# A change to a kernel

A Trainium2 kernel in Tile. Each change is traced through the code before it is run; then its result is given, and at the end why.

## The inputs

From the reference program:

~~~python
D_MODEL = 1024
BATCH = 1
SEQ = 256
DEPTH = 2
HEAD_DIM = 64
GDN_WIDTH = 3 * D_MODEL // 8
CONV_WIDTH = D_MODEL // 4
FOX_WIDTH = D_MODEL - GDN_WIDTH - CONV_WIDTH
MIX_WIDTH = GDN_WIDTH + CONV_WIDTH + FOX_WIDTH
GDN_HEADS = GDN_WIDTH // HEAD_DIM
FOX_HEADS = FOX_WIDTH // HEAD_DIM
GDN_SHORT_CONV = 4
GDN_CHUNK = 64
CONV_KERNEL = 31
FOX_BLOCK = 128
FFN_DENSE = ((8 * D_MODEL // 3 + 127) // 128) * 128
N_EXPERTS = 8
TOP_K = 2
FFN_EXPERT = 7 * D_MODEL // 2
MOE_BLOCK = 128
N_DENSE = (DEPTH + 1) // 2
N_MOE = DEPTH // 2
DEEPNORM_ALPHA = (2 * DEPTH) ** 0.25
DEEPNORM_BETA = (8 * DEPTH) ** -0.25
LN_EPS = 1e-5
NORM_EPS = 1e-6
IN_SIZES = (GDN_WIDTH, GDN_WIDTH, GDN_WIDTH, GDN_HEADS, GDN_HEADS, GDN_WIDTH,
            2 * CONV_WIDTH,
            FOX_WIDTH, FOX_WIDTH, FOX_WIDTH, FOX_HEADS)
IN_COLS = sum(IN_SIZES)
CHUNK = 64
WINDOW = 128
WIN_CHUNKS = WINDOW // CHUNK
BAND = (WIN_CHUNKS + 1) * CHUNK
ATTN_WIDTH = D_MODEL // 2
LRU_WIDTH = D_MODEL
def setup_inputs(seed=0):
    out = dict(first_inputs(seed))
    for name, value in second_inputs(seed + 1).items():
        if name != "x":
            out[name + "_2"] = value
    return out
def setup_inputs(seed=0):
    import zlib
    import numpy as np
    out = dict(_drawn_inputs(seed))
    spreads = {}
    factors = {'gdn_norm_w': 3.478,
     'cnv_dw_b': 3.565,
     'cnv_ln_g': 3.551,
     'cnv_ln_b': 7.442,
     'gate_bias_2': 3.543,
     'attn_sinks_2': 23.894,
     'lru_ba_2': 8.0,
     'lru_bx_2': 4.388,
     'mem_norm_2': 8.0,
     'conv_b_2': 2.873,
     'ffn2_norm_2': 4.315}
    for name, (base, spread) in spreads.items():
        noise = np.random.default_rng([zlib.crc32(name.encode()), seed]).standard_normal(out[name].shape)
        drawn = base * np.exp(spread * noise) if base else spread * noise
        out[name] = jnp.asarray(drawn.astype(out[name].dtype))
    for name, factor in factors.items():
        out[name] = (out[name] * factor).astype(out[name].dtype)
    return out
~~~

## The kernel

This version passes the check below. Parts that the changes do not touch are left out, as marked.

~~~python
import math
from itertools import chain
from contextlib import ExitStack
import numpy as np
import concourse.bass as bass
import concourse.tile as tile
from concourse import mybir
F32 = mybir.dt.float32
F32R = mybir.dt.float32r
BF16 = mybir.dt.bfloat16
I32 = mybir.dt.int32
AF = mybir.ActivationFunctionType
# ... lines 13 to 16 left out
D = 1024
# ... lines 18 to 23 left out
CH = 2048
# ... lines 25 to 29 left out
    same = (j // 64) == (c // 64)
# ... lines 31 to 80 left out
def _params(inp):
    cols, rows = {}, {}
    g = lambda n: np.asarray(inp[n])
    for l in range(2):
# ... lines 85 to 90 left out
        for n in ("cnv_dw_b", "cnv_ln_g", "cnv_ln_b", "ln_mix_g", "ln_mix_b", "ln_ffn_g", "ln_ffn_b"):
# ... lines 92 to 111 left out
_SHAPES = {
    'mix_scale': (2, 1024), 'gdn_conv_w': (2, 4, 1152), 'gdn_a_log': (2, 6), 'gdn_dt_bias': (2, 6),
    'gdn_norm_w': (2, 64), 'cnv_dw_w': (2, 31, 256), 'cnv_dw_b': (2, 256), 'cnv_ln_g': (2, 256),
    'cnv_ln_b': (2, 256), 'fox_f_bias': (2, 6), 'ln_mix_g': (2, 1024), 'ln_mix_b': (2, 1024),
    'ln_ffn_g': (2, 1024), 'ln_ffn_b': (2, 1024), 'ffn1_norm_2': (2, 1024), 'mix_norm_2': (2, 1024),
    'gate_bias_2': (2, 3072), 'attn_sinks_2': (2, 8), 'conv_w_2': (2, 4, 1024), 'conv_b_2': (2, 1024),
    'lru_ba_2': (2, 1024), 'lru_bx_2': (2, 1024), 'lru_lambda_2': (2, 1024), 'mem_norm_2': (2, 1024),
    'ffn2_norm_2': (2, 1024), 'final_norm_2': (1024,),
}
_z = {k: np.zeros(s, np.float32) for k, s in _SHAPES.items()}
_c, _r = _params(_z)
P_OFF, _pa = _pack(_c, 1)
R_OFF, _ra = _pack(_r, 0)
P_N, R_N = _pa.shape[1], _ra.shape[0]
SMALL = {
    'x': (128, KD, T), 'mem': (128, KD, T), 'cst': C_ARR.shape, 'pc': (128, P_N), 'pr': (1, R_N),
    'wrt': (128, KD, NE), 'lru': (2, 2, 128, 8, 64),
}
STREAM = {
    's1': 2 * D * 3218 + 2 * D * D + 3 * D * FF,
    'sm': NE * 3 * D * FE,
    's2': 2 * (D * 6400 + 512 * D + D * D + 512 * D + D * D + D * D + 6 * D * FF),
}
RAW = 4
NG2 = 12
CS = 1024
FIRST = 768
NHL = 4
LATE = 1
MORE = 2
AHEAD = 2
FREE = 1
PRE = 4
FILL = dict(s='c'*4,g='c'*7)
WHOLE = 'wwwwwpppwww'
# ... lines 147 to 153 stand in the diff
QPERM = [0, 4, 1, 5, 2, 6, 3, 7]
class K:
    def __init__(self, tc, nc, a, ctx):
        self.tc, self.nc, self.a, self.ctx = tc, nc, a, ctx
        self.log = {s: [] for s in STREAM}
        self.pos = {s: 0 for s in STREAM}
        self.cur = None
        ep = lambda **kw: ctx.enter_context(tc.tile_pool(**kw))
        self.base = ep(name="base", bufs=1)
        self.wp = ep(name="wp", bufs=1)
        dram = ep(name="dram", bufs=1, space=bass.MemoryType.DRAM)
        self.kv = [dram.tile([128, KD, T], F32, name=f"kv{l}") for l in range(2)]
        self.kvdone, self.later = [[], []], []
        self.pm = ep(name="pm", bufs=1, space=PSUM)
        self.ph = None
        self.spare = ()
        self.more, self.nraw, self.apart, self.early = 0, 0, False, []
        self.lazy, self.nlazy, self.pin, self.free = None, 0, False, 0
    def act(self, out, in_, func, bias=0.0, scale=1.0, **kw):
        if func == AF.Copy:
            return self.nc.scalar.activation(out, in_, func, scale=scale, **kw)
        return self.nc.scalar.activation(out, in_, func, bias=bias, scale=scale, **kw)
    def tt(self, out, a, b, op):
        return self.nc.vector.tensor_tensor(out=out, in0=a, in1=b, op=op)
    def ts(self, out, a, s1, op0, s2=None, op1=None):
        if op1 is None:
            return self.nc.vector.tensor_scalar(out=out, in0=a, scalar1=s1, scalar2=None, op0=op0)
        return self.nc.vector.tensor_scalar(out=out, in0=a, scalar1=s1, scalar2=s2, op0=op0, op1=op1)
    def stt(self, out, a, s, b, op0, op1):
        return self.nc.vector.scalar_tensor_tensor(out=out, in0=a, scalar=s, in1=b, op0=op0, op1=op1)
    def mm(self, out, l, r, start, stop, **kw):
        return self.nc.tensor.matmul(out, lhsT=l, rhs=r, start=start, stop=stop, skip_group_check=True, **kw)
    def mm3(self, out, lp, rp, start, stop):
        (lh, ll), (rh, rl) = lp, rp
        self.mm(out, lh, rh, start, False)
# ... lines 189 to 272 left out
    def run_pieces(self, st, pieces, pre=None, whole=False):
        i = 0
        while i < len(pieces):
            n, j = 0, i
            while j < len(pieces) and n + pieces[j][4] <= (FIRST if pre and not i else CH):
# ... lines 278 to 284 left out
                raw = pre
            o = 0
            while whole and i < j:
                w = pieces[i][4]
                yield pieces[i], raw[:, o:o + w]
                o += w
                i += 1
            while i < j:
                w, m = 0, i
                while m < j and w + pieces[m][4] <= CS:
                    w += pieces[m][4]
                    m += 1
                hi = self.wp.tile([128, CS], F32R, name="hi", tag="hi", bufs=NHL)
                lo = self.wp.tile([128, CS], F32R, name="lo", tag="lo", bufs=NHL)
                two = (self.act(hi[:, :w], raw[:, o:o + w], AF.Copy),
                       self.tt(lo[:, :w], raw[:, o:o + w], hi[:, :w].bitcast(F32), ALU.subtract))
                self.free -= 1
                if self.pin and self.free < 0:
                    for inst in two:
                        self.tc.keep_in_program_order(inst)
                o += w
                w = 0
                for q in pieces[i:m]:
                    yield q, (hi[:, w:w + q[4]], lo[:, w:w + q[4]])
                    w += q[4]
                i = m
    def preload(self, st, pieces, m):
        i = 0
        for _ in range(m):
            n, j = 0, i
            while j < len(pieces) and n + pieces[j][4] <= CH:
                n += pieces[j][4]
                j += 1
            self.early.append((pieces[i:j], self.load_chunk(st, pieces[i:j], n)))
            i = j
    def raw(self):
# ... lines 321 to 332 stand in the diff
        off = self.pos[st]
        self.pos[st] += 128 * n
        self.log[st].append((tuple(pieces), off, n))
        raw = self.raw()
        src = self.a[st][off:off + 128 * n].rearrange("(p n) -> p n", p=128)
        self.nc.sync.dma_start(out=raw[:, :n], in_=src)
        return raw
    def bank(self, tag="mm", shape=(2, 256), dt=F32):
        return self.pm.tile([128] + list(shape), dt, name="ps_" + tag, tag=tag, bufs=PSB[tag])
    def sb(self, shape, name, dt=F32, bufs=1):
        return self.ph.tile([128] + list(shape), dt, name=name, tag=name, bufs=bufs)
    def projS(self, *args, **kw):
        for _ in self.projG(*args, **kw):
            pass
    def projG(self, st, groups, K_, rhs, evict, korder=None, hook=None, pre=None, pin=False, whole=None):
        order = korder or list(range(K_))
        pieces = self.pieces(groups, order)
        it = self.run_pieces(st, pieces, pre, whole is not None)
        i0, m = 0, 0
        self.pin, self.free = self.lazy is not None, FREE
        for g in groups:
            banks = [self.bank('mm' if j < PSB['mm'] else 'fx') for j in range((len(g) + 1) // 2)]
            for n, k in enumerate(order):
                for j in range(len(g)):
                    if pin:
                        self.pin, self.free = m % (CS // 128) == 0, 0
                    _, lp = next(it)
                    if pin:
                        self.pin = False
                    m += 1
                    if whole is not None:
                        self.mm(banks[j // 2][:, j % 2], lp, whole[:, k], (n == 0 and (j % 2 == 0)), (n == K_ - 1))
                        if m % 4 == 0 and (n, j) != (K_ - 1, len(g) - 1):
                            yield
                        continue
# ... lines 368 to 384 left out
    def projM(self, *args, **kw):
        for _ in self.projMG(*args, **kw):
            pass
    def projMG(self, st, name, idx, col0, w, K_, lhs, evict, tag="mm", pin=False, whole=None):
        pieces = [(name, idx, k * 128, col0, w) for k in range(K_)]
        it = self.run_pieces(st, pieces, None, whole is not None)
        banks = [self.bank(tag, shape=(512,)) for _ in range(2)]
        for k in range(K_):
# ... lines 393 to 398 left out
            _, rp = next(it)
# ... lines 400 to 411 left out
        st = self.bank("st", shape=(2, 2)) if st is None else st
# ... lines 413 to 456 left out
    def ln_finish(self, st, n, eps):
        m = self.small([2, 2], "ln_m")
        self.ts(m, st[:, :2, :2], 1.0 / n, ALU.mult)
        v = self.small([2], "ln_v")
        self.tt(v, m[:, :, 0], m[:, :, 0], ALU.mult)
        self.tt(v, m[:, :, 1], v, ALU.subtract)
        self.ts(v, v, 0.0, ALU.max, eps, ALU.add)
        r = self.rstd(v, "ln")
        mr = self.small([2], "ln_mr")
        self.stt(mr, m[:, :, 0], -1.0, r, ALU.mult, ALU.mult)
        b = self.bank("sm")
        for i, col in enumerate((r, mr)):
            for t in range(2):
                self.mm(b[:, i, t * 128:t * 128 + 128], col[:, t:t + 1].to_broadcast([128, 128]), self.c("ident"),
                        start=(i == 0 and t == 0), stop=True)
        return b
    def rms_finish(self, st, n=D, out=None):
# ... lines 474 to 480 left out
        R = out[0] if out else self.small([T], "R", bufs=2)
# ... lines 482 to 497 left out
        return self.tc.tile_pool(name="phase", bufs=1)
    def ffn(self, st, n1, n3, n2, idx, evict, rms=None, mid=None, mid2=None):
        box = {}
        h = self.ph.tile([128, KF, T], F32R, name="ffh", tag="ffh", bufs=1)
        l = self.ph.tile([128, KF, T], F32R, name="ffl", tag="ffl", bufs=1)
        def ev(i, n, ps):
            f = i // 2
            R = box.get('R')
# ... lines 506 to 519 left out
        self.projS(st, self.up_groups(n1, n3, idx), KD, rhs, ev)
# ... lines 521 to 534 left out
    def resid_ln(self):
        z = self.new_x("z")
        st, add = self.stats(KD, True)
        x = self.x
        def ev(c0, n, ps):
            for i in range(n):
                c = c0 + i
                self.stt(z[:, c], x[:, c], ALPHA, ps[:, i], ALU.mult, ALU.add)
                add(c, z[:, c])
        return z, st, ev
    def ln_apply(self, z, b, gname, bname, hl=True, gain=None):
        x = self.new_x("x")
        h, l = self.new_hl() if hl else (None, None)
        st, add = self.stats(KD, False) if gain else (None, None)
        def chunk(c):
            t1 = self.tmp()
            self.tt(t1, z[:, c], b[:, 0], ALU.mult)
            self.tt(t1, t1, b[:, 1], ALU.add)
            self.act(x[:, c], t1, AF.Identity, bias=self.p(bname, c), scale=self.p(gname, c))
            if hl:
                self.split(h[:, c], l[:, c], x[:, c], self.p(gain, c) if gain else None)
            if gain:
                add(c, x[:, c])
        self.lazy, self.nlazy = chunk, 0
        self.x, self.xh, self.xl = x, h, l
        return st
    def ffn_block1(self, l):
        with self.phase() as self.ph:
            z, st, ev = self.resid_ln()
            self.ffn('s1', 'ffn_w1', 'ffn_w3', 'ffn_w2', l, ev, mid=self.mem_stats,
                     mid2=(lambda: self.mem_load('b2')) if UNITS['b2'] else None)
            b = self.ln_finish(st, D, 1e-5)
            self.ln_apply(z, b, f"ln_ffn_g{l}", f"ln_ffn_b{l}")
            self.mem_units('b2')
    def resid_rms(self, scale, gain):
        z = self.new_x("z")
        st, add = self.stats(KD, False)
        x = self.x
        h, l = self.new_hl() if gain else (None, None)
        def ev(c0, n, ps):
# ... lines 575 to 580 left out
        return z, st, h, l, ev
    def softmax_T(self, segs, sink=None, scale=1.0):
# ... lines 583 to 585 left out
        pp = self.ph.tile([128, 2, T], F32, name="fp", tag="fp", bufs=2)
# ... lines 587 to 594 left out
        if sink is not None:
            es = self.small([2], "fes", bufs=4)
            self.act(es[:, :ns], m[:, :ns], AF.Exp, bias=sink)
            self.tt(sm[:, :ns], sm[:, :ns], es[:, :ns], ALU.add)
# ... lines 599 to 606 left out
        sT = self.ph.tile([128, 4, 128], F32, name="fpT", tag="fpT", bufs=3)
# ... lines 608 to 613 left out
    def mixer1(self, l, first=False):
        with self.phase() as self.ph:
            self._mixer1(l, first)
    def _mixer1(self, l, first):
# ... lines 618 to 622 left out
        qkv = [self.g2("qkv") for _ in range(3)]
# ... lines 624 to 628 left out
        def ev_qkv(first):
            def ev(i0, n, ps):
# ... lines 631 to 644 left out
            return ev
# ... lines 646 to 692 left out
        def fill(p):
            for n in p:
                if n == 'c':
                    next(stream, None)
                else:
                    for _ in range(int(n)):
# ... lines 699 to 703 left out
        self.tt(a1, a1, bc(self.r("sgn")), ALU.mult)
        le = self.small([76], "le", bufs=1)
        lr, e1 = [le[:, i:j].rearrange("p (t c) -> p t c", t=2) for i, j in ((0, 24), (24, 60))]
        self.act(e1, a1, AF.Abs)
        n = 60
        if not self.once:
            self.act(le[:, 60:], self.lam, AF.Abs)
            for i in range(2):
                self.act(self.negA[i], self.r(f"alog{i}"), AF.Exp)
            n = 76
        self.act(le[:, 24:n], le[:, 24:n], AF.Exp, scale=-1.0)
        self.ts(le[:, 24:n], le[:, 24:n], 1.0, ALU.add)
        self.ts(lr, ss, 1e-6, ALU.add)
        self.act(le[:, :n], le[:, :n], AF.Ln)
        self.ts(lr, lr, -0.5, ALU.mult)
        if not self.once:
            sp = self.lspt
            self.ts(sp, self.lam, -1.0, ALU.mult, 0.0, ALU.max)
            self.tt(sp, sp, le[:, 60:], ALU.add)
            self.ts(sp, sp, -4.0, ALU.mult)
            self.once = True
        self.stt(a1, a1, 0.0, e1, ALU.max, ALU.add)
        val = self.small([2, 18], "val", bufs=1)
        self.stt(val, a1, -1.0, bc(self.negA[l]), ALU.mult, ALU.mult)
        g, lnb, logf = val[:, :, 0:6], val[:, :, 6:12], val[:, :, 12:18]
        fill(FILL.get('l', ''))
        oS = self.gdn(l, qkv, lr, g, lnb, fill)
        fill('c' * 40)
        fill('9999')
        mh, ml = self.new_hl()
        self.fox(l, fq, fk, fv, logf, mh, ml)
        self.conv_norm(l, G)
        self.act(G, G, AF.Silu)
        for i in range(2):
            self.split(mh[:, 3 + i], ml[:, 3 + i], G[:, 3 + i], self.p(f"mix_scale{l}", 3 + i))
# ... lines 739 to 757 stand in the diff
        return self.ph.tile([128] + list(shape), F32, name=name, tag="g2", bufs=NG2)
    def rows_r(self, src, ps_rows):
        n = src.shape[2]
        rx = self.ph.tile([128, 2, 128], F32, name="rx", tag="rx", bufs=1)
        self.nc.gpsimd.memset(rx, 0.0)
        hi = rx[:, :, 0:n]
        hr = self.small([2, 12], "rxh", F32R, bufs=1)
        self.act(hr[:, :, :n], src, AF.Copy)
        self.nc.vector.tensor_copy(out=hi, in_=hr[:, :, :n].bitcast(F32))
        self.tt(rx[:, :, 32:32 + n], src, hi, ALU.subtract)
        for t in range(2):
            self.tr(ps_rows[:, t], rx[:, t])
    def gdn_squares(self, qkv):
        ss = self.bank("sm", shape=(2, 12))
        for i in range(6):
            sq = self.tmp("zq")
            self.act(sq, qkv[i // 3][:, i % 3], AF.Square)
            for t in range(2):
                self.mm(ss[:, t, 2 * i:2 * i + 2], sq[:, t * 128:t * 128 + 128], self.c("hsel"),
                        start=(i == 0 and t == 0), stop=True)
        return ss
    def gdn(self, l, qkv, lr, g, lnb, fill):
        nc = self.nc
        q, k, v = qkv
        H = lambda i, par: 2 * i + par
        gcp = self.bank("sm", shape=(2, 12))
        for t in range(2):
            self.mm(gcp[:, t, 0:6], self.c("U64"), g[:, t], start=(t == 0), stop=True)
            self.mm(gcp[:, t, 6:12], self.c("B64"), g[:, t], start=False, stop=True)
        rv = self.small([2, 12], "rv", bufs=1)
        cb, rA = rv[:, :, 0:6], rv[:, :, 6:12]
        self.tt(cb, lr[:, :, 6:12], gcp[:, :, 0:6], ALU.subtract)
        self.stt(rA, lr[:, :, 0:6], -math.log(8.0), gcp[:, :, 0:6], ALU.add, ALU.add)
        rL = self.small([2, 6], "rL", bufs=1)
        self.tt(rL, lr[:, :, 6:12], gcp[:, :, 0:6], ALU.add)
# ... lines 793 to 798 left out
        rows = self.ph.tile([128, T], F32R, name="rows", tag="rows", bufs=1)
        self.act(rows, rp.rearrange("p t c -> p (t c)"), AF.Copy)
        def decay(kind, mask, bias):
            out = [self.g2(f"dec{t}", (2, 3, 128)) for t in range(2)]
            for i in range(3):
# ... lines 804 to 806 left out
                for par in range(2):
                    hh = kind * 6 + H(i, par)
                    self.mm(pd[:, par].rearrange("p t c -> p (t c)"), self.selc[:, hh:hh + 1].to_broadcast([128, 128]),
# ... lines 810 to 829 left out
        kbe = self.g2("kbe", (2, 6, 64))
        kd = self.g2("kd", (2, 6, 64))
        vb = self.g2("vb", (2, 6, 64))
# ... lines 833 to 847 left out
        At = [self.g2("A", (6, 128)) for _ in range(2)]
        dl = self.ph.tile([128, 12, 16], F32, name="dl", tag="dl", bufs=1)
# ... lines 850 to 854 left out
        xt = self.ph.tile([128, 12, 16], F32, name="xt16", tag="xt16", bufs=1)
        nc.vector.tensor_copy(out=xt, in_=d16)
        prod = self.ph.tile([128, 12 * 16], F32, name="xpr", tag="xpr", bufs=1)
        for i0 in range(0, 16, 2):
            dd = self.ph.tile([128, 2, 192], F32, name="dd", tag="dd", bufs=2)
# ... lines 860 to 871 left out
        X = [self.g2("X", (6, 128)) for _ in range(2)]
        XT = [self.g2("XT", (6, 128)) for _ in range(2)]
# ... lines 874 to 878 left out
        for b in LEVELS:
            for t in range(2):
# ... lines 881 to 898 left out
                n = self.ph.tile([128, 6, 2 * b], F32, name="xc", tag=f"xc{b}", bufs=2)
# ... lines 900 to 905 left out
        qg = self.g2("qg")
# ... lines 907 to 921 left out
        wT = self.g2("wT", (3, 2, 128))
        u = self.g2("u", (2, 6, 64))
# ... lines 924 to 935 left out
        vn = self.g2("vn", (2, 3, 128))
        oS = self.g2("oS", (3, T))
# ... lines 938 to 977 left out
    def gdn_out(self, l, oS, G, mh, ml):
        og = self.g2("og")
        for i in range(3):
            self.stt(og[:, i], oS[:, i], self.gnm[l][:, i:i + 1], G[:, i], ALU.mult, ALU.mult)
        for t in range(2):
# ... lines 983 to 998 left out
            self.split(mh[:, 0:3, s], ml[:, 0:3, s], og[:, :, s])
    def conv_taps(self, l, uu):
        acc = self.cv = self.ph.tile([128, 2, T], F32, name="cvacc", tag="cv", bufs=1)
# ... lines 1002 to 1009 left out
    def conv_norm(self, l, G):
        acc = self.cv
        st, add = self.stats(2, True)
        for i in range(2):
            add(i, acc[:, i])
        b = self.ln_finish(st, 256, 1e-5)
# ... lines 1016 to 1019 left out
            self.act(G[:, 3 + i], t1, AF.Identity, bias=self.p(f"cnv_ln_b{l}", i), scale=self.p(f"cnv_ln_g{l}", i))
    def fox(self, l, fq, fk, fv, logf, mh, ml):
        pc = self.bank("fx", shape=(2, 6))
        self.mm(pc[:, 0], self.c("triU"), logf[:, 0], start=True, stop=True)
        self.mm(pc[:, 1], self.c("one").to_broadcast([128, 128]), logf[:, 0], start=False, stop=False)
        self.mm(pc[:, 1], self.c("triU"), logf[:, 1], start=False, stop=True)
        cc = self.small([2, 6], "fcc", bufs=1)
        self.act(cc, pc, AF.Copy)
        pr = self.bank("fx", shape=(2, 128))
        self.rows_r(cc, pr)
        cr = self.ph.tile([128, T], F32R, name="cr", tag="cr", bufs=1)
        self.act(cr, pr.rearrange("p t c -> p (t c)"), AF.Copy)
        for i in range(3):
            PT = []
            for par in range(2):
                hp = slice(par * 64, par * 64 + 64)
                h = 2 * i + par
                ps = self.bank("mm", shape=(512,))
                segs = []
                for t, a, n in ((0, 0, 128), (1, 256, 256)):
                    qt = slice(t * 128, t * 128 + 128)
                    self.mm(ps[:, a:a + T], self.selc[:, 12 + h:13 + h].to_broadcast([128, 128]), cr, start=(t == 0),
                            stop=False)
                    self.mm(ps[:, a:a + T], cr[:, qt], self.selc[:, h:h + 1].to_broadcast([128, T]), start=False,
                            stop=False)
                    self.mm(ps[:, a + n - 128:a + n], self.identb, self.masks["mC"], start=False, stop=False)
                    self.mm(ps[:, a:a + n], fq[hp, i, qt], fk[hp, i, :n], start=False, stop=True)
                    segs.append((ps[:, a:a + n], n))
                PT.append(self.softmax_T(segs))
            po = self.bank("fx", shape=(T,))
            for par in range(2):
                h = 2 * i + par
                for t in range(2):
                    for kt in range(t + 1):
                        self.mm(po[par * 64:par * 64 + 64, t * 128:t * 128 + 128], fv[:, kt, h * 64:h * 64 + 64],
                                PT[par][t][:, kt], start=(kt == 0), stop=(kt == t))
# ... lines 1056 to 1061 stand in the diff
            return st
    def router_weights(self, l):
        sm = lambda sh, n: self.small(sh, n, bufs=1)
        g, b = (self.p(f"ln_mix_{n}{l}") for n in "gb")
        wb = sm([KD, NE], "rwb")
        self.rw9, s, self.rws = sm([KD, NE + 1], "rw9"), sm([2, NE], "rwp"), sm([2, NE], "rws")
        self.ag = sm([2, KD], "rag")
        bc = lambda v: v[:, :, None].to_broadcast([128, KD, NE])
        self.tt(self.rw9[:, :, :NE], self.wrt, bc(g), ALU.mult)
        self.nc.gpsimd.memset(self.rw9[:, :, NE:], 1.0)
        self.tt(wb, self.wrt, bc(b), ALU.mult)
        for i, w in enumerate((self.rw9[:, :, :NE], wb)):
            self.nc.vector.tensor_reduce(out=s[:, i], in_=w.rearrange("p k e -> p e k"), axis=AX.X, op=ALU.add)
        for i, v in enumerate((g, b)):
            self.ts(self.ag[:, i], v, ALPHA, ALU.mult)
        self.trib = self.base.tile([128, 2, 128], BF16, name="trib")
        self.nc.gpsimd.tensor_copy(out=self.trib[:, 0], in_=self.c("triS"))
        self.nc.gpsimd.memset(self.trib[:, 1], 1.0)
        ps = self.bank("sm", shape=(2, NE))
        self.mm(ps.rearrange("p a e -> p (a e)"), self.c("one").to_broadcast([128, 128]), s.rearrange("p a e -> p (a e)"),
                start=True, stop=True)
        self.act(self.rws, ps, AF.Copy)
    def resid_moe(self):
# ... lines 1085 to 1091 stand in the diff
                s = slice(t * 128, t * 128 + 128)
                self.mm(st[:, t, 2:11], z[:, c, s], self.rw9[:, c], start=(c == 0 and t == 0), stop=(c == KD - 1))
                if c % 4 == 0:
                    pt[t] = self.bank("sm", shape=(4, 128))
                self.tr(pt[t][:, c % 4], z[:, c, s])
                if c == 3:
                    self.act(zt[t], pt[t], AF.Copy)
            if c == 0:
                keep['q'] = self.base.tile([128, T], F32, name="sq", tag="sq", bufs=1)
                self.act(keep['q'], z[:, c], AF.Square)
                return
            zq = self.tmp("zq")
            self.act(zq, z[:, c], AF.Square)
            if c < KD - LATE:
                self.tt(keep['q'], keep['q'], zq, ALU.add)
                return
            for q in (keep['q'], zq) if c == KD - LATE else (zq,):
                for t in range(2):
                    self.mm(st[:, t, 0:1], q[:, t * 128:t * 128 + 128], self.c("one"), start=False, stop=(c == KD - 1))
        def ev(c0, n, ps):
            for c in range(c0, c0 + n):
                self.stt(z[:, c], x[:, c], ALPHA, ps[:, c - c0], ALU.mult, ALU.add)
                add(c)
        return z, (st, zt, pt), ev
    def route(self, z, st, zt, pt):
        nc = self.nc
        m = self.small([2], "ln_mu")
        self.ts(m, st[:, :, 2 + NE], 1.0 / D, ALU.mult)
        v = self.small([2], "ln_v")
        self.tt(v, m, m, ALU.mult)
        self.stt(v, st[:, :, 0], 1.0 / D, v, ALU.mult, ALU.subtract)
        self.ts(v, v, 0.0, ALU.max, 1e-5, ALU.add)
        r = self.rstd(v, "ln")
        mr = self.small([2], "ln_mr")
        self.stt(mr, m, -1.0, r, ALU.mult, ALU.mult)
        lg, wt = self.small([2, NE], "lg"), self.small([2, NE], "lgw")
        for t in range(2):
            self.stt(wt[:, t], self.rws[:, 0], mr[:, t:t + 1], self.rws[:, 1], ALU.mult, ALU.add)
            self.stt(lg[:, t], st[:, t, 2:2 + NE], r[:, t:t + 1], wt[:, t], ALU.mult, ALU.add)
        pair = lambda w, ax: (w[:, :, :, None] if ax else w[:, :, None, :]).to_broadcast([128, 2, NE, NE])
        gt, eq = self.tmp("rgt", (2, NE, NE)), self.tmp("req", (2, NE, NE))
        self.tt(eq, pair(lg, 0), pair(lg, 1), ALU.is_equal)
        low = self.c("low8").rearrange("p (a b) -> p a b", a=NE)[:, None].to_broadcast([128, 2, NE, NE])
        self.tt(eq, eq, low, ALU.mult)
        self.tt(gt, pair(lg, 0), pair(lg, 1), ALU.is_gt)
        self.tt(gt, gt, eq, ALU.add)
        place = self.small([2, NE], "place")
        nc.vector.tensor_reduce(out=place, in_=gt, axis=AX.X, op=ALU.add)
        sel = self.small([2, NE], "sel", BF16)
        self.ts(sel, place, 1.5, ALU.is_lt)
        rp = self.bank("fx", shape=(3, NE))
        for j, i, t in ((0, 0, 0), (1, 1, 0), (1, 0, 1), (2, 1, 0), (2, 1, 1)):
            self.mm(rp[:, j], self.trib[:, i], sel[:, t], start=(j == 0), stop=True)
# ... lines 1145 to 1155 stand in the diff
        for t in range(2):
            hi = part(xth, t, 1)
            self.act(hi, pt[t], AF.Identity, bias=mr[:, t:t + 1], scale=r[:, t:t + 1])
            self.tt(part(xtl, t, 1), x1[t], hi.bitcast(F32), ALU.subtract)
        rank = self.small([2, NE], "rank")
        self.stt(rank, rp[:, 0:2], 1.0, sel, ALU.add, ALU.mult)
        self.ts(rank, rank, -1.0, ALU.add)
        def rest():
            mx = self.small([2], "gmx")
            nc.vector.tensor_reduce(out=mx, in_=lg, axis=AX.X, op=ALU.max)
            bc = lambda w: w[:, :, None].to_broadcast([128, 2, NE])
            gate = self.small([2, NE], "gatee")
            self.tt(gate, lg, bc(mx), ALU.subtract)
            self.act(gate, gate, AF.Exp)
            self.tt(gate, gate, sel, ALU.mult)
            gs = self.small([2], "gsum")
            nc.vector.tensor_reduce(out=gs, in_=gate, axis=AX.X, op=ALU.add)
            nc.vector.reciprocal(gs, gs)
            self.tt(gate, gate, bc(gs), ALU.mult)
            cnt = self.small([1], "cnt")
            nc.vector.tensor_reduce(out=cnt, in_=rp[:, 2], axis=AX.X, op=ALU.max)
            cnti = self.small([1], "cnti", I32)
            nc.vector.tensor_copy(out=cnti, in_=cnt)
            return gate, cnti
        def rest2():
            b = self.bank("st")
            for i, col in enumerate((r, mr)):
                for t in range(2):
                    self.mm(b[:, i, t * 128:t * 128 + 128], col[:, t:t + 1].to_broadcast([128, 128]), self.c("ident"),
                            start=(i == 0 and t == 0), stop=True)
            acc = self.new_x("acc")
            for c in range(KD):
                self.tt(acc[:, c], z[:, c], b[:, 0], ALU.mult)
                self.tt(acc[:, c], acc[:, c], b[:, 1], ALU.add)
            return acc
        def rest3(acc):
            for c in range(KD):
                self.act(acc[:, c], acc[:, c], AF.Identity, bias=self.ag[:, 1, c:c + 1], scale=self.ag[:, 0, c:c + 1])
        tok = lambda w: w.rearrange("p t c b a -> p t (c b) a")
        return tok(xth), tok(xtl), rank, rest, rest2, rest3
    def _moe(self, l):
        nc = self.nc
        xth, xtl, rank, rest, rest2, rest3 = self.routed
        box = {}
        def gates():
            box['gate'], box['cnti'] = rest()
            return box['gate']
        def sums(n):
            if n == 0:
                box['acc'] = rest2()
            else:
                rest3(box['acc'])
            return box['acc']
        box['st'] = self.bank("st", shape=(2, 2))
# ... lines 1210 to 1216 stand in the diff
        pos, log = self.pos['sm'], self.log['sm']
        self.pos['sm'], self.log['sm'] = 0, []
        with self.tc.If(rv > 128):
            for es in (range(SPLIT), range(SPLIT, NE)):
                self._experts(l, xth, xtl, rank, lambda: gate, lambda n: acc, 1, None, es)
        again, self.pos['sm'], self.log['sm'] = self.log['sm'], pos, log
        self.early, self.apart = early, False
        self._experts(l, xth, xtl, rank, lambda: gate, lambda n: acc, 0, add, range(SPLIT, NE))
        assert self.log['sm'] == again
        self.mem_load('b4', 'b5')
        self.mem_units('b4')
        st = box['st']
        b = self.ln_finish(st, D, 1e-5)
        st = self.ln_apply(acc, b, f"ln_ffn_g{l}", f"ln_ffn_b{l}", gain="ffn1_norm_20")
        self.mem_units('b5')
        return st
    def up_pieces(self, e, fb, names=('moe_w1', 'moe_w3')):
        return [(n, e, k * 128, fb * 512, 512) for n in names for k in range(KD)]
    def _experts(self, l, xth, xtl, rank, gates, sums, tile_, add, es):
        nc = self.nc
        NB = FE // 512
        if tile_:
            rk = self.small([2, NE], "rank2")
            self.ts(rk, rank, -128.0 * tile_, ALU.add)
            rank = rk
        xg, st = {}, {}
        def prep(e0):
            oh = self.ph.tile([128, 2, 2, 128], F32R, name="oh", tag="oh", bufs=2)
            for t in range(2):
                for e in range(2):
                    self.ts(oh[:, t, e], self.c("iota"), rank[:, t, e0 + e:e0 + e + 1], ALU.is_equal)
            h = self.ph.tile([128, KD, 2, 128], F32R, name="xgh", tag="xgh", bufs=2)
            lo = self.ph.tile([128, KD, 2, 128], F32R, name="xgl", tag="xgl", bufs=2)
            for c in range(KD):
                ps = self.bank("sm", shape=(2, 128))
                n = 0
                for t in range(2):
                    for src in (xth, xtl):
                        self.mm(ps, src[:, t, c], oh[:, t], start=(n == 0), stop=(n == 3))
                        n += 1
                x32 = self.ph.tile([128, 2, 128], F32, name="xg32", tag="xg32", bufs=2)
                g, b = self.p(f"ln_mix_g{l}", c), self.p(f"ln_mix_b{l}", c)
                if e0 or c % 2:
                    self.act(x32, ps, AF.Identity, bias=b, scale=g)
                    self.act(h[:, c], x32, AF.Copy)
                else:
                    self.ts(x32, ps, g, ALU.mult, b, ALU.add)
                    self.act(h[:, c], ps, AF.Identity, bias=b, scale=g)
                self.tt(lo[:, c], x32, h[:, c].bitcast(F32), ALU.subtract)
            if e0 == es[0]:
                st['gate'] = gates()
            gate = st['gate']
            oht = self.ph.tile([128, 2, 2, 128], F32R, name="oht", tag="oht", bufs=2)
# ... lines 1270 to 1283 left out
        def up(e, fb):
            h, lo = xg[e][:2]
            ps = {}
            for n in ('moe_w1', 'moe_w3'):
                ps[n] = self.bank(shape=(512,))
                pieces = self.up_pieces(e, fb, (n,))
                for (_, _, r, _, _), wp in self.run_pieces('sm', pieces):
                    k = r // 128
                    self.mm3(ps[n], (h[:, k], lo[:, k]), wp, start=(k == 0), stop=(k == KD - 1))
            s = self.ph.tile([128, 4, 128], F32, name="es", tag="es", bufs=2)
# ... lines 1294 to 1297 left out
        def down(e, fb, s):
# ... lines 1299 to 1301 left out
            hh = self.ph.tile([128, 4, 128], F32R, name="hh", tag="hh", bufs=2)
            hl = self.ph.tile([128, 4, 128], F32R, name="hl", tag="hl", bufs=2)
            self.split(hh, hl, pt)
# ... lines 1305 to 1308 left out
            def part(i, w, j):
                self.mm3(st['y'][i], (hh[:, j], hl[:, j]), w, start=(fb == 0 and j == 0), stop=(end and j == 3))
            if last:
                for i in range(2):
                    pieces = [('moe_w2', e, fb * 512 + j * 128, i * 512, 512) for j in range(4)]
                    for (_, _, r, _, _), w in self.run_pieces('sm', pieces):
                        part(i, w, (r % 512) // 128)
# ... lines 1316 to 1318 left out
            for (_, _, r, _, _), w in self.run_pieces('sm', pieces):
                for i in range(2):
                    part(i, [v[:, i * 512:i * 512 + 512] for v in w], (r % 512) // 128)
# ... lines 1322 to 1324 left out
        def finish(e, i):
            oht, gs = xg[e][2:]
            yh = self.ph.tile([128, 4, 128], F32R, name="yh", tag="yh", bufs=2)
            yl = self.ph.tile([128, 4, 128], F32R, name="yl", tag="yl", bufs=2)
# ... lines 1329 to 1340 left out
        prep(es[0])
        acc = sums(0)
        pend = None
        for e in es:
            for fb in range(NB):
# ... lines 1346 to 1351 left out
                if e % 2 == 1 and fb == 2 and e + 1 in es:
                    prep(e + 1)
        down(*pend)
    def u(self, tag, name, dt=F32, shape=(T,)):
        return self.ph.tile([128] + list(shape), dt, name=name, tag=tag, bufs=NU[tag])
    def ffn_block2(self, n, l, st, gain):
        with self.phase() as self.ph:
            z, st2, h, lo, ev = None, None, None, None, None
# ... lines 1360 to 1365 left out
            z, st2, h, lo, _ = box['r']
# ... lines 1367 to 1371 left out
        st, add = self.stats(KD, False)
# ... lines 1373 to 1381 left out
    def mem_load(self, *at):
        self.mts = {}
        for l in sorted(set(l for a in at for l, _ in UNITS[a])):
            mt = self.raw().rearrange("p (k t) -> p k t", k=KD)
            self.nc.sync.dma_start(out=mt, in_=self.a['mem'])
            for k in range(KD):
                self.act(mt[:, k], mt[:, k], AF.Copy, scale=self.p(f"mem_norm_2{l}", k))
            self.mts[l] = mt
    def mem_units(self, at):
        for l, u in UNITS[at]:
            mt = self.mts[l]
            ps = self.bank("mm" if at in ("b3", "b4") else "sm")
            h = u % 2
            n = 0
            for (_, _, r, c, w), wt in self.run_pieces('s2', self.mem_pieces(l, u), whole=True):
                k = r // 128
                if u < 2:
                    self.mm(ps[:, n % 2], wt, mt[:, k], n == 0, k == KD - 1)
                else:
                    for t in range(2):
                        self.mm(ps[:, t], mt[:, k, t * 128:t * 128 + 128], wt, n == 0 and t == 0, k == KD - 1)
                n += 1
            self.kvdone[l].append(u)
            self.later.append((l, u, ps))
        if at in ("b3", "b4"):
            self.mem_evict()
# ... lines 1408 to 1415 left out
    def mem_kv(self, l):
        R, r = self.mem
        done = self.kvdone[l]
        km = [self.u("w", "km") for _ in range(4)]
        vm = [[self.u("w", "vm") for _ in range(2)] for _ in range(2)]
# ... lines 1421 to 1435 left out
        mh = [self.u("m", "mmh", F32R) for _ in range(KD)]
        ml = [self.u("m", "mml", F32R) for _ in range(KD)]
        got = set()
        def pr(k):
            if k not in got:
                got.add(k)
                for inst in self.split(mh[k], ml[k], mt[:, k], self.p(f"mem_norm_2{l}", k)):
                    self.tc.keep_in_program_order(inst)
            return mh[k], ml[k]
# ... lines 1445 to 1457 left out
    def mixer2(self, l, st):
        with self.phase() as self.ph:
            return self._mixer2(l, st)
    def _mixer2(self, l, st):
# ... lines 1462 to 1468 left out
        gi = [self.u("m", "gi") for _ in range(KD)]
# ... lines 1470 to 1475 left out
        aa = [self.u("w", "aa") for _ in range(KD)]
# ... lines 1477 to 1494 left out
        yr = [self.u("br", "yr") for _ in range(KD)]
# ... lines 1496 to 1500 left out
        self.projS('s2', [cl[i:i + 2] for i in range(0, KD, 2)], KD, self.xhl, ev_y,
                   hook=lambda: [lru(next(step)) for _ in range(2)])
        qs = [self.u("w", "qs") for _ in range(4)]
# ... lines 1504 to 1515 left out
        oh = [self.u("br", "oh", F32R) for _ in range(4)]
        ol = [self.u("br", "ol", F32R) for _ in range(4)]
        dist = self.c("dist")
        for i in range(4):
            PT = []
            for kv in range(2):
# ... lines 1522 to 1525 left out
                ss = self.ph.tile([128, 384], F32, name="ss", tag="ss", bufs=2)
# ... lines 1527 to 1545 left out
        lh = [self.u("br", "lh", F32R) for _ in range(KD)]
        ll = [self.u("br", "ll", F32R) for _ in range(KD)]
# ... lines 1548 to 1551 left out
        cq = [self.u("w", "cq") for _ in range(4)]
# ... lines 1553 to 1557 left out
        mh = [self.u("br", "mah", F32R) for _ in range(4)]
        ml = [self.u("br", "mal", F32R) for _ in range(4)]
        for i in range(4):
# ... lines 1561 to 1569 left out
            self.split(mh[i], ml[i], po)
        gates = {}
        def ev_g(c):
            def ev(i, n, ps):
# ... lines 1574 to 1577 left out
            return ev
        gcol = lambda c: [[(W, l, o['g'] + b * D + c * 128)] for b in range(3)]
        gh = [self.u("m", "gh", F32R) for _ in range(KD)]
        gl = [self.u("m", "gl", F32R) for _ in range(KD)]
        def merge(c):
            br = (('w_attn_out_2', 4, oh, ol), ('w_mem_out_2', 4, mh, ml), ('w_lru_out_2', 8, lh, ll))
            first = None
            for b, (n, K_, h_, l_) in zip((0, 2, 1), br):
                g = gates[c, b]
                def ev(i, n_, ps):
                    self.stt(g, g, 1.0, ps[:, 0], ALU.add, ALU.mult)
                self.projS('s2', [[(n, l, c * 128)]], K_, lambda k: (h_[k], l_[k]), ev)
# ... lines 1590 to 1601 left out
        z, st2, h, lo, ev = self.resid_rms(1.0, f"ffn2_norm_2{l}")
        groups = [[('w_out_2', l, c * 128) for c in range(0, 4)]] + [[('w_out_2', l, c * 128)] for c in range(4, 8)]
        self.projS('s2', groups, KD, lambda k: (gh[k], gl[k]), ev)
# ... lines 1605 to 1616 left out
        st, add = self.stats(KD, False)
# ... lines 1618 to 1620 left out
    def final(self, st, out):
        R, _ = self.rms_finish(st)
# ... lines 1623 to 1626 left out
    def lru_load(self, l):
        nc = self.nc
        w = [self.u("m", "lruw", shape=(2, 128)) for _ in range(KD)]
# ... lines 1630 to 1646 left out
        st = self.moe(1)
# ... lines 1648 to 1652 left out
def _weight(inp, name, idx):
# ... lines 1654 to 1662 left out
    if name == 'w_in_2':
        q = w[:, :512].reshape(D, 8, 64)[:, QPERM].reshape(D, 512)
        return np.concatenate([q, w[:, 512:]], 1)
    if name == 'w_attn_out_2':
        return w.reshape(8, 64, D)[QPERM].reshape(512, D)
# ... lines 1668 to 1703 left out
def kernel(**inputs):
# ... lines 1705 to 1714 left out
    return np.ascontiguousarray(y.transpose(2, 1, 0).reshape(T, D))[None]
~~~

## The check

Each version is built for the chip and then run in the instruction-level simulator with its race detector on. The run must end, and the outputs must be finite and agree with the reference within bounds. A version can fail by a data race, a semaphore race, a deadlock, NaN or inf, wrong values, a read of memory that it has not written, or a refusal by the build. The simulator fills memory that was never written with NaN and refuses most reads of bytes that still belong to an earlier tile. Tile gives a tile its slot at its first write; tiles of one tag take their slots in the order in which the code first writes them, while other ready work may be reordered; a deadlock over slots is found when the kernel is built. The race detector takes semaphore waits and drains, with what follows from them, as order. Queue order serves between TensorE's matmuls and transposes, except in the row-tile case below; on another engine it does not order a compute instruction's write after an earlier compute instruction's read, whatever the distance. It also counts as data races, when nothing orders them, two engines on one PSUM bank and 32-partition quadrant, reads included; two matmuls from different row tiles of one tiling mode into one bank and quadrant; and two Pool instructions in which different Q7 cores both read or both write the same 16 partitions, the cores being counted from each operand's start partition. A wait on an engine's compute instruction covers its earlier compute instructions. Most reads of SBUF or PSUM bytes last written under another tensor's name are refused, padding included.

## Change 1, to the kernel above

~~~diff
--- before.py
+++ after.py
@@ -147,7 +147,7 @@
 PG = 2
 SPLIT = 4
 SPARE = ('xgh', 'xgl')
-UNITS = {'b1': (), 'b2': (), 'b3': ((0, 0), (0, 1)), 'b4': ((0, 2), (0,3)), 'b5': ()}
+UNITS = {'b1': (), 'b2': (), 'b3': (), 'b4': ((0, 2),), 'b5': ((0, 3),)}
 SETUP = (2, 5)
 NU = {'br': 32, 'm': 16, 'w': 18}
 PSB = {'mm': 3, 'sm': 2, 'fx': 2, 'st': 1}
@@ -321,12 +321,12 @@
         if self.more and self.apart:
             return self.ph.tile([128, CH], F32, name="raw2", tag="raw2", bufs=self.more)
         if self.more:
+            i = self.nraw
             self.nraw += 1
-            i = self.nraw - (RAW + self.more)
-            if 0 < i <= len(self.spare):
-                t = self.spare[i - 1]
-                return self.ph.tile([128, CH], F32, name="raw3", tag=t, bufs=2)
-            if self.nraw % (RAW + self.more) == 0 or self.nraw % (RAW + self.more) > RAW:
+            if self.more <= i < self.more + len(self.spare):
+                return self.ph.tile([128, CH], F32, name="raw3", tag=self.spare[i - self.more], bufs=2)
+            i -= len(self.spare) if i >= self.more else 0
+            if i % (RAW + self.more) < self.more:
                 return self.ph.tile([128, CH], F32, name="raw2", tag="raw2", bufs=self.more)
         return self.wp.tile([128, CH], F32, name="raw", tag="raw", bufs=RAW)
     def load_chunk(self, st, pieces, n):
@@ -739,19 +739,18 @@
         self.gdn_out(l, oS, G, mh, ml)
         if l == 1:
             self.router_weights(l)
-        z, st, ev = self.resid_ln() if l == 0 else self.resid_moe()
+            self.mixed = mh, ml
+            return
+        z, st, ev = self.resid_ln()
+        self.mem_load('b1')
+        self.mix_out(l, mh, ml, ev)
+        b = self.ln_finish(st, D, 1e-5)
+        self.ln_apply(z, b, f"ln_mix_g{l}", f"ln_mix_b{l}")
+        self.mem_units('b1')
+    def mix_out(self, l, mh, ml, ev):
         order = [5, 6, 7, 3, 4, 0, 1, 2]
         groups = [[('w_out', l, c * 128) for c in range(0, 6)]] + [[('w_out', l, c * 128)] for c in range(6, 8)]
-        at = 'b1' if l == 0 else 'b3'
-        self.mem_load(at)
         self.projS('s1', groups, KD, lambda k: (mh[:, k], ml[:, k]), ev, korder=order)
-        if l == 1:
-            self.routed = self.route(z, *st)
-            self.mem_units(at)
-            return
-        b = self.ln_finish(st, D, 1e-5)
-        self.ln_apply(z, b, f"ln_mix_g{l}", f"ln_mix_b{l}")
-        self.mem_units(at)
     def g1(self, name):
         return self.ph.tile([128, 3, 128], F32, name=name, tag="g1", bufs=6)
     def g2(self, name, shape=(3, T)):
@@ -1056,6 +1055,11 @@
             self.split(mh[:, 5 + i], ml[:, 5 + i], po, self.p(f"mix_scale{l}", 5 + i))
     def moe(self, l):
         with self.phase() as self.ph:
+            z, st, ev = self.resid_moe()
+            self.mem_load('b3')
+            self.mix_out(l, *self.mixed, ev)
+            self.routed = self.route(z, *st)
+            self.mem_units('b3')
             self.more, self.nraw, self.spare = MORE, 0, SPARE
             st = self._moe(l)
             self.more = 0
@@ -1085,7 +1089,7 @@
         z = self.new_x("z")
         x = self.x
         st = self.bank("st", shape=(2, 12))
-        zt = [self.g2("zt", (4, 128)) for _ in range(2)]
+        zt = [self.ph.tile([128, 4, 128], F32, name="zt", tag="es", bufs=2) for _ in range(2)]
         pt, keep = [None, None], {}
         def add(c):
             for t in range(2):
@@ -1145,11 +1149,11 @@
         xth, xtl = self.new_hl()
         xth, xtl = [w.rearrange("p (t c) (b a) -> p t c b a", t=2, b=2) for w in (xth, xtl)]
         part = lambda w, t, h: w[:, t, 2 * h:2 * h + 2].rearrange("p c b a -> p (c b) a")
-        x1 = [self.g2("x32", (4, 128)) for _ in range(2)]
+        x1 = [self.ph.tile([128, 4, 128], F32, name="x1", tag="hh", bufs=2) for _ in range(2)]
         for t in range(2):
             self.ts(x1[t], pt[t], r[:, t:t + 1], ALU.mult, mr[:, t:t + 1], ALU.add)
         for t in range(2):
-            x0, hi = self.g2("x32", (4, 128)), part(xth, t, 0)
+            x0, hi = self.ph.tile([128, 4, 128], F32, name="x0", tag="hl", bufs=2), part(xth, t, 0)
             self.act(hi, zt[t], AF.Identity, bias=mr[:, t:t + 1], scale=r[:, t:t + 1])
             self.act(x0, zt[t], AF.Identity, bias=mr[:, t:t + 1], scale=r[:, t:t + 1])
             self.tt(part(xtl, t, 0), x0, hi.bitcast(F32), ALU.subtract)
@@ -1210,7 +1214,9 @@
         add = self.stats(KD, True, 0, box['st'])[1]
         self._experts(l, xth, xtl, rank, gates, sums, 0, add, range(SPLIT))
         gate, acc, cnti = box['gate'], box['acc'], box['cnti']
+        more, self.more = self.more, 0
         self.preload('sm', self.up_pieces(SPLIT, 0), PRE)
+        self.more = more
         rv = nc.values_load(cnti[0:1, 0:1], min_val=0, max_val=T,
                             skip_runtime_bounds_check_because="a count of at most 256 tokens")
         early, self.early, self.apart = self.early, [], True
~~~

### Trace

1. The hunks in order.
- `UNITS`: 'b3' becomes empty, 'b4' holds (0,2), 'b5' holds (0,3). Touches `mem_load`, `mem_units`, `kvdone`, `later`, banks "mm" and "sm", stream 's2'.
- `raw()`: new order of tags raw2, spare (xgh, xgl) and raw while `self.more` is set.
- `_mixer1`: for l == 1 it stores `mh, ml` and returns; the w_out projection moves to `mix_out`.
- `moe`: `resid_moe`, `mix_out`, `route` and the 'b3' calls now run in the moe phase pool.
- `resid_moe`: `zt` moves from tag g2 to tag es, 2 slots.
- `route`: `x1` moves to tag hh, `x0` to tag hl, 2 slots each.
- `_moe`: `self.more` is 0 around `preload`, so 4 chunks take tag raw.

2. What crosses the phase boundary? `mixer1` runs `with self.phase() as self.ph: self._mixer1(l, first)`, and `phase()` returns `self.tc.tile_pool(name="phase", bufs=1)`. The early `return` closes that pool, and `moe` opens another. Values made in the first and read in the second: `mh, ml`, `self.x`, `self.rw9`, `self.rws`, `self.ag`, `self.trib`.
- `trib` is `self.base.tile(...)`, which outlives the phase.
- `mh, ml` come from `new_hl()`, whose body is left out. `ln_apply` keeps `self.xh, self.xl` from `new_hl()` for the next block, and the old `route` handed `xth, xtl` from the mixer phase to `_moe`, so these tiles outlive a phase.
- `rw9`, `rws`, `ag` come from `self.small(sh, n, bufs=1)`, body left out. Before the change `ag` was written in the mixer phase and read by `rest3` in the moe phase, and `rank`, `r`, `mr`, `lg`, `sel` crossed likewise. So `small` draws from a longer-lived pool. Tags rw9 and rws have one printed writer each, `router_weights`, so nothing overwrites them before `self.mm(st[:, t, 2:11], z[:, c, s], self.rw9[:, c], ...)`.

3. Order of allocations in the long-lived pools. Old sequence for l == 1: `router_weights`, `resid_moe`, `mem_load`, `projS`, `route`, `mem_units`. The new sequence is the same, with a pool change after `router_weights`. The `new_x`, `new_hl`, "st" and "sm" rotations are unaltered up to `route`. The body of `tmp` is left out, so its pool is not settled; its tiles (`zq`, `rgt`, `req`) are written and read within one call.

4. Tag es: `zt[0]`, `zt[1]` take both slots, each 4·128·4 = 2048 bytes, equal to `s`. `self.act(zt[t], pt[t], AF.Copy)` writes them at c == 3 on ScalarE from PSUM, which is legal. `route` reads them in the two `self.act(..., zt[t], AF.Identity, ...)` lines. Can the first `s` of `up` wait for ever? It needs `zt[0]` released; those reads depend only on `r`, `mr`, and `up` itself depends on `xth`, which those reads produce. The release comes first, so there is no cycle.

5. Tags hh and hl. `x1[0]`, `x1[1]` take both hh slots, written by `self.ts(x1[t], pt[t], ...)` and last read by `self.tt(part(xtl, t, 1), x1[t], ...)`. `x0` takes hl slot 0 at t = 0 and slot 1 at t = 1, written by ScalarE and read once by `self.tt(part(xtl, t, 0), x0, ...)`. Three tags hold six live tiles in six slots. The later `hh`, `hl` tiles in `down` are written whole by `self.split(hh, hl, pt)` under their own names before `mm3` reads them. The tag mixes F32 and F32R of equal size; raw3 (F32) on tag xgh (F32R) shows that a tag takes both. VectorE reading `pt[t]` and ScalarE reading `pt[t]` later share a bank; Tile serialises that pair, and those lines are unchanged.

6. `raw()` by hand, MORE = 2, RAW = 4, two spares. Calls i = 0, 1: below `more`, i % 6 < 2, raw2 slots 0, 1. i = 2: xgh; i = 3: xgl. i = 4 to 7 reduce to 2 to 5: raw. i = 8, 9 reduce to 6, 7, remainder 0, 1: raw2. The cycle is then four raw, two raw2. Does the spare block `prep`? `prep(0)` is traced first and takes slot 0 of xgh and xgl (8·2·128·4 = 8192 bytes, equal to CH·4). raw3 takes slot 1 of each during the first `up` calls and is released once its split is read. `prep(2)` comes at e = 1, fb = 2 and needs that slot only. The main `prep(4)` comes only after the `If`, whose own `prep` calls take these slots first. The spares are taken earlier than before (calls 3, 4 against 7, 8), which only frees them sooner.

7. `preload` with `more` = 0. The pieces are 16 of width 512, so 4 chunks of 2048, all on tag raw, filling RAW = 4 slots across the `If`. Inside the `If`, `self.apart` is True and `self.more` is restored to 2, so `raw()` returns raw2 only, and no raw2 tile is held by the preload. After the `If`, `self.early = early` gives the four chunks to expert 4, which frees them. No raw tile from 'b3' is pending, because `mem_load('b3')` loops over an empty set. `nraw` does not advance during the preload, which shifts the cycle and nothing else. No slot cycle appears.

8. Removed 'b3' units. Gone are one `mt` load, two "mm" banks and their evictions. `mem_units('b3')` still calls `mem_evict()` with `later` empty; its body is left out. Who now makes units (0,0) and (0,1), the K halves for layer 0? `mem_kv` reads `done = self.kvdone[l]`, now [2, 3]. Layer 1 has `done` = [] in the passing version, so a path for units not done exists, with `pr(k)` splitting `mt`. How it treats [2, 3] lies in lines left out; the presence of `done` points to a per-unit test. The weight stream follows `self.log[st]`, which records pieces in issue order, so the 's2' total is unchanged if each unit is loaded once.

9. 'b4' and 'b5'. `mem_load('b4', 'b5')` loads one `mt` for l = 0 with `more` = 2; it holds one raw or raw2 slot until unit (0,3). Unit (0,2) goes to an "mm" bank and is evicted at once. Unit (0,3) takes `self.bank("sm")` after `ln_finish` took `b` from "sm"; both slots are then live. `ln_apply` is lazy, so `b` is read in the next projection, and (0,3) waits in `later`. Does a third "sm" request come before both are consumed? `rms_finish` in the next block may ask for one; its body and the call that evicts `later` are left out. The printed distinction `if at in ("b3", "b4")` shows that deferred eviction is provided for 'b5', but no passing unit uses it. Accumulation flags: `n == 0 and t == 0` starts the bank once, and t = 1 overwrites cleared columns, as the Trainium skill, PSUM — Partial Sum Buffer, allows for disjoint columns; its warning about a second start does not apply.

10. Space. The moe phase gains no printed tag, since es, hh, hl are reused; any `tmp` tags are small. The total cannot be formed.

11. Weighing. No printed line gives a certain fault. The open points are the deferred "sm" bank of (0,3), which could deadlock the build, and `mem_kv` with `done` = [2, 3]; both turn on lines left out. The riskiest new access on the page is the read of `mh, ml` and `rw9` after the mixer phase closes, closed by `self.x, self.xh, self.xl = x, h, l` and the earlier crossing of `ag`. The forecast is a pass.

Verdict before the run: it passes the check (chance of passing: 66 in 100).

### Result

The version passed the check.

## Why change 1 passed

A near version deadlocked:

~~~text
DeadlockException: Deadlock detected!
Tile raw2_10587 (needed by I-10488, BassTileConditionalBlock from kernel.py::1223) is waiting for a slot of tag 'raw2' (without tag= or offset=, a tile's tag is its name) of pool 'phase' (bufs=2); all of that tag's slots are held by raw2_10477, raw2_10479.
Tile raw_19547 (needed by I-19548, InstDMACopy from kernel.py::338) is waiting for a slot of tag 'raw' (without tag= or offset=, a tile's tag is its name) of pool 'wp' (bufs=4); all of that tag's slots are held by raw_10473, raw_10475, raw_19502, raw_19524.
If the tiles on a line above must be live at the same time, raise bufs= for their tag or give some of them another tag.
[cut]
~~~

From that version to this one:

~~~diff
--- before.py
+++ after.py
@@ -1215,5 +1215,7 @@
         self._experts(l, xth, xtl, rank, gates, sums, 0, add, range(SPLIT))
         gate, acc, cnti = box['gate'], box['acc'], box['cnti']
+        more, self.more = self.more, 0
         self.preload('sm', self.up_pieces(SPLIT, 0), PRE)
+        self.more = more
         rv = nc.values_load(cnti[0:1, 0:1], min_val=0, max_val=T,
                             skip_runtime_bounds_check_because="a count of at most 256 tokens")
~~~

The weakest place is the slot budget across `with self.tc.If(rv > 128):`. Tile schedules a conditional block as one unit. The four preloaded chunks (PRE = 4) are read only after it, once `self.early, self.apart = early, False` hands them back. Inside the block `self.more and self.apart` sends every chunk to raw2, two slots, so the block cannot get a slot while tiles read only after it hold both. The rule comes from the code and the message.

`more, self.more = self.more, 0` keeps it. With `more` at 0, `raw()` falls to its last line, and all four chunks take tag raw, exactly RAW = 4 slots.

The near version lacks that line. Experts 0 to 3 likely make 4·3·1024·3584/(128·2048) = 168 calls, if the chunks are full (the chunking lines are left out). Then i = 168 to 171 reduce to 166 to 169, remainders 4, 5, 0, 1: raw, raw, raw2, raw2. The message fits: raw2_10587, needed by the conditional block, waits on raw2_10477 and raw2_10479, while raw_10473 and raw_10475 hold raw slots. The build found it, so no program existed. The kernel before the change also preloaded without the guard; its older order put calls 169 to 172 at remainders 1 to 4, all raw.

On a chip. No chip run of this version is shown, and a pass in the simulator leaves that open.

The trace in hindsight. The forecast was right. Step 7 decided it: the preload takes raw only, the `If` takes raw2 only, so no held tile blocks the block. It did not count where the preload would land unguarded, and step 11 named `mh, ml` and `rw9` as the riskiest access instead of this budget. Steps 2, 3, 8 and 9 rested on left-out bodies (`new_hl`, `small`, `tmp`, `mem_kv`, `mem_evict`, `rms_finish`), step 5 on the left-out `split`, and step 10 formed no total. The pass settles, for the build and the simulator, the deferred "sm" bank of unit (0,3), `mem_kv` with `done` = [2, 3], and the space.

To carry over. When a change reorders which tag a rotating allocator hands out, count the calls up to any tile held across a `tc.If` block. Those held tiles must not fill all the slots of a tag that the block itself allocates.
